# A change to a kernel

A Trainium2 kernel in raw Bass for eight cores. Each change is traced through the code before it is run; then its result is given, and at the end why.

## The inputs

From the reference program:

~~~python
D_MODEL = 1024
BATCH = 4
SEQ = 4096
DEPTH = 1
N_META = 16
CONV_WIDTH = D_MODEL
CONV_KERNEL = 31
POOL_WIDTH = D_MODEL
POOL_WINDOWS = (2, 4, 8, 16)
N_POOL_GROUPS = len(POOL_WINDOWS)
POOL_GROUP_DIM = POOL_WIDTH // N_POOL_GROUPS
N_BRANCHES = 2
D_FF = int(math.ceil(8 * D_MODEL / 3 / 256) * 256)
D_IN = 2 * CONV_WIDTH + POOL_WIDTH + N_BRANCHES * D_MODEL
RMS_EPS = 1e-6
LN_EPS = 1e-5
kernel_name = "hybrid_conv_pool_gated_encoder_block"
def setup_inputs(seed: int = 0) -> dict:
    key = jax.random.key(seed)
    ks = jax.random.split(key, 24)
    f32 = jnp.float32
    L, D = DEPTH, D_MODEL
    def nrm(k, shape, fan_in):
        return jax.random.normal(k, shape, f32) * (fan_in ** -0.5)
    def gain(k, shape):
        return 1.0 + 0.05 * jax.random.normal(k, shape, f32)
    return {
        "x": jax.random.normal(ks[0], (BATCH, SEQ, D), f32),
        "meta_tokens": jax.random.normal(ks[1], (N_META, D), f32),
        "g_mix": gain(ks[2], (L, D)),
        "w_in": nrm(ks[3], (L, D, D_IN), D),
        "b_gate": 0.02 * jax.random.normal(ks[4], (L, N_BRANCHES * D), f32),
        "w_dw": nrm(ks[5], (L, CONV_KERNEL, CONV_WIDTH), CONV_KERNEL),
        "b_dw": 0.02 * jax.random.normal(ks[6], (L, CONV_WIDTH), f32),
        "ln_g": gain(ks[7], (L, CONV_WIDTH)),
        "ln_b": 0.02 * jax.random.normal(ks[8], (L, CONV_WIDTH), f32),
        "w_conv_out": nrm(ks[9], (L, CONV_WIDTH, D), CONV_WIDTH),
        "w_pool": nrm(ks[10], (L, N_POOL_GROUPS, POOL_GROUP_DIM, POOL_GROUP_DIM), POOL_GROUP_DIM),
        "pool_scale": gain(ks[11], (L, POOL_WIDTH)),
        "w_pool_out": nrm(ks[12], (L, POOL_WIDTH, D), POOL_WIDTH),
        "w_o": nrm(ks[13], (L, D, D), D),
        "g_ffn": gain(ks[14], (L, D)),
        "w_ffn_gate": nrm(ks[15], (L, D, D_FF), D),
        "w_ffn_up": nrm(ks[16], (L, D, D_FF), D),
        "w_ffn_down": nrm(ks[17], (L, D_FF, D), D_FF),
        "g_final": gain(ks[18], (D,)),
    }
~~~

## The kernel

This version passes the check below. Parts that the changes do not touch are left out, as marked.

~~~python
import collections
import numpy as np
import concourse.bass as bass
import concourse.mybir as mybir
from concourse.bass_utils import run_bass_kernel_spmd
F32 = mybir.dt.float32
BF16 = mybir.dt.bfloat16
ALU = mybir.AluOpType
AF = mybir.ActivationFunctionType
D = 1024
KC = 8
SEQ = 4096
BATCH = 4
NMETA = 16
DFF = 2816
NFC = DFF // 128
NCORES = 8
TOK = 2048
TT = 512
NB = TOK // TT
HALO = 15
NPC = 5
PW = 416
EXT = NPC * PW
HE = EXT // 2
HP = PW // 2
NG = 16
KW = 31
WINS = (2, 4, 8, 16)
RMS_EPS = 1e-6
LN_EPS = 1e-5
NSLOT = 9
NZT = 21
PIECES = ((0, 256), (256, 256), (512, 256), (768, 416), (1184, 448), (1632, 448))
NX = len(PIECES)
RW = TOK // 2 + 12
RWP = 1040
HALVES = ((0, 1024), (1024, 1024))
S_W = 1040
FD_PARTS = ((0, 0, TT), (1, 0, TT), (2, 0, TT), (3, 0, 256), (3, 256, 256))
(PC_BGA, PC_BGB, PC_PSC, PC_GMIX, PC_GFFN, PC_GFIN) = range(0, 48, 8)
PC_BDW, PC_LNG, PC_LNB = 48, 64, 80
PC_COLS = 96
START = """q00 q01 q03 q02 a00 a01 a02 a03 S0 q11 n00 q10 n01 a10 q12 q13 a11 a12 t00 a13 t02 S1 t01 q23 n10 t03
# ... lines 45 to 48 left out
REACH = {0: (HALO // 2 - 1, PIECES[0][1]), NX - 1: (0, HALO + TOK + 7 - PIECES[-1][0])}
def window_steps(c):
    return max(1, WINS[c // 2].bit_length() - 1 + (WINS[c // 2] > 2))
def rix(g):
    return g % 2 + (4 if g // 2 == KC - 1 else 2 * (g // 2 % 2))
class Plan:
# ... lines 55 to 68 left out
    def put(self, *name):
        self.order.append(name)
    def pump(self, n):
        for _ in range(n):
            if self.bg:
                self.step(self.bg.popleft())
# ... lines 75 to 106 left out
    def load(self, n=1):
        for _ in range(n):
            if self.nld < len(self.weights):
                self.put("ld", self.nld)
                self.nld += 1
    def release(self, *names):
        for n in names:
            self.freed.append(n)
            self.load()
# ... lines 116 to 150 left out
    def windows_done(self, c):
        while ("w", c, 1, window_steps(c) - 1) in self.bg:
            self.step(self.bg.popleft())
    def vg(self, c):
        for p in range(NPC):
            self.put("vg", c, p)
            if p == 2:
                self.put("ao", c, 0)
            self.pump(1)
        self.put("ao", c, 1)
        self.release(f"gate{c}", f"val{c}")
    def conv(self, c):
        self.windows_done(c)
        for g in (2 * c, 2 * c + 1):
            for h in range(2):
                self.put("cv", g, h)
            self.put("acc", g)
            self.pump(1)
            if g + 4 < NG:
                self.put("cw", g + 4)
    def ztile(self, key):
        i, by = self.zfree.popleft()
        self.z[key] = i
        self.zfrom[key] = by
        return i
# ... lines 176 to 188 left out
        self.ztile("po3")
# ... lines 190 to 249 left out
    def gate(self, n, c, b):
        self.ztile((n, c, b))
        self.put(n, c, b)
    def pooled(self, c, b):
        while not self.zfree:
            self.pump(1)
        self.gate("B", c, b)
        self.put("P", c, b)
        self.pump(1)
    def merge(self, c, b):
        self.put("C", c, b)
        for n in "AB":
            self.zfree.append((self.z[n, c, b], ("C", c, b)))
    def fold(self, g):
        for ki in range(2):
            for h in range(2):
                self.put("fold", g, ki, h)
        if g == 1:
            self.zfree.append((self.z["po3"], ("fold", 1, 1, 1)))
            self.release("wpl1", "po2")
        else:
            self.release(f"wpl{g}", f"po{2 * g}", f"po{2 * g + 1}")
        self.pump(2)
    def stage_ffn(self):
# ... lines 274 to 301 left out
                self.put("wfd", j - 2)
        for b in range(3):
            self.put("h2", b)
        for n in range(len(FD_PARTS)):
            for c in range(KC):
                self.put("fd", n, c)
                if c == 1 and n > 0:
                    self.put("sp", n - 1)
                if c == (4 if n == 4 else 3) and n > 0:
                    self.put("on", n - 1)
                    if n == 1:
                        self.put("h2", 3)
        self.put("sp", 4)
        self.put("on", 4)
    def tiles_of(self, name):
        k = name[0]
        if k == "t":
            return [(name, [f"pool{name[2]}"])]
        if k == "vg":
            return [(("gt",) + name[1:], [f"gate{name[1]}"]), (("vl",) + name[1:], [f"val{name[1]}"])]
        if k in "AB":
            return [(name, [f"g{k}{name[1]}"])]
        if k == "C":
            return [(name, [f"co{name[1]}"])]
        if k == "fold":
            g = name[1]
            return [(name, [f"wpl{g}", f"po{2 * g}", f"po{2 * g + 1}"])]
        if k == "lnst":
            return [(("lm", name[1]), []), (("lq", name[1]), [])]
        if k == "wo":
            return [(name, [f"wo{name[2]}"])]
        if k == "gu":
            return [(("fg",) + name[1:], [f"fg{name[1]}"]), (("fu",) + name[1:], [f"fu{name[1]}"])]
        if k in ("S", "cv", "P", "rs", "fd", "sp"):
            return [(name, [])]
        return []
    def count(self):
        self.nth = {}
        kinds = collections.Counter()
        self.tile, self.bank, self.before, self.final = {}, {}, {}, {}
        had = {}
        ring = 0
        for name in self.order:
            kinds[name[0]] += 1
            self.nth[name] = kinds[name[0]]
            for key, weights in self.tiles_of(name):
                self.tile[key] = len(self.tile) + 1
                for w in weights:
                    self.final[w] = self.tile[key]
                if key[0] in ("S", "rs", "sp") or key in (("lm", 0), ("lq", 0)):
                    continue
                self.bank[key] = ring % 6
                self.before[key] = had.get(ring % 6)
                had[ring % 6] = key
                ring += 1
        self.slot, self.loads = {}, {}
        used = collections.Counter()
        where = list(range(NSLOT)) + [None] * len(self.weights)
        for n, w in enumerate(self.weights):
            s = n if n < NSLOT else self.slot[self.freed[n - NSLOT]]
            used[s] += 1
            self.slot[w] = s
            self.loads[w] = 16 * used[s]
class Queue:
    def __init__(self, engine):
        self.engine = engine
        self.passed = {}
    def wait_ge(self, sem, value):
        if value > self.passed.get(id(sem), 0):
            self.passed[id(sem)] = value
            self.engine.wait_ge(sem, value)
def build_nc():
    nc = bass.Bass("TRN2", target_bir_lowering=False)
    plan = Plan()
    nth, tile, z = plan.nth, plan.tile, plan.z
    def din(name, shape, dt=F32):
        return nc.dram_tensor(name, list(shape), dt, kind="ExternalInput")
# ... lines 379 to 389 left out
    ic_d = din("invc", [128, 32])
    cw_d = din("cw", [NG, 128, 512])
    pm_d = din("pmask", [128, 128])
    out_d = nc.dram_tensor("out", [NB, 128, KC * TT], F32, kind="ExternalOutput")
    r_d = nc.dram_tensor("rd", [2 * NB, TT], F32, kind="Internal")
    h1_d = nc.dram_tensor("h1d", [NB, 128, KC * TT], F32, kind="Internal")
    a_d = nc.dram_tensor("ad", [KC, 128, 2, HE], BF16, kind="Internal")
    top = nc.sbuf_top
    cur = [(nc.sbuf_base + 63) // 64 * 64]
    def at(name, shape, dt, off):
        t = nc.alloc_sbuf_tensor_at(name, list(shape), dt, offset=off)
        assert off + int(np.prod(shape[1:])) * mybir.dt.size(dt) <= top, (name, off, top)
        return t
    def reserve(nbytes):
        off = cur[0]
        cur[0] += (nbytes + 63) // 64 * 64
        assert cur[0] <= top, (cur[0], top)
        return off
    def alloc(name, shape, dt):
        return at(name, shape, dt, reserve(int(np.prod(shape[1:])) * mybir.dt.size(dt)))
    pc = alloc("pc_s", [128, PC_COLS], F32)
    ones = alloc("ones_s", [128, 128], F32)
    invc = alloc("invc_s", [128, 32], F32)
# ... lines 413 to 417 left out
    oB = reserve(KC * EXT * 4)
# ... lines 419 to 421 left out
    oZ = reserve(NZT * 2048)
# ... lines 423 to 435 left out
    pmask = at("pmask_s", [128, 128], F32, oW + 8192)
# ... lines 437 to 448 left out
    po3 = at("po3t", [128, 1024], BF16, oZ + z["po3"] * 2048)
    h1b = [at(f"h1b{i}", [128, KC, TT], F32, o) for i, o in enumerate((oM, oM + 16384, oZ + 16384, oW))]
    sq1 = [at(f"sq1_{i}", [128, TT], F32, oZ + i * 2048) for i in range(3)]
    ac1 = [at(f"ac1_{i}", [128, TT], F32, oZ + 6144 + i * 2048) for i in range(2)]
    sgf = [at(f"sgf{i}", [128, TT], F32, oZ + 10240 + i * 2048) for i in range(3)]
    vT = at("vT", [128, KC, TOK], BF16, oA)
    foff = [oM + i * 4096 for i in range(8)] + [oW + i * 4096 for i in range(4)] + \
           [oB + i * 4096 for i in range(10)]
    fT = [at(f"fT{j}", [128, TOK], BF16, foff[j]) for j in range(NFC)]
    FDB = NFC * 128 * 2
    fdoff = [oB + 40960 + i * FDB for i in range(4)] + [oZ + 16384 + i * FDB for i in range(4)]
    rq = [at(f"rq{i}", [128, 128], F32, oZ + 38912 + i * 512) for i in range(2)]
    rb = at("rb", [128, TT], F32, oZ + 38912 + 1024)
    wfd = [at(f"wfd{c}", [128, NFC, 128], BF16, fdoff[c]) for c in range(KC)]
    h2b = [at(f"h2b{i}", [128, KC, TT], F32, o) for i, o in enumerate((oA, oA + 16384, oS))]
    ps = [nc.alloc_psum_tensor(f"ps{i}", [128, 512], F32) for i in range(8)]
    sem = nc.alloc_semaphore
    d_x = [sem(f"d_x{i}") for i in range(NX)]
    d_pc, d_invc, d_pmask, d_po3, d_out = (sem(f"d_{n}") for n in ("pc", "invc", "pmask", "po3", "out"))
    d_slot = [sem(f"d_slot{i}") for i in range(NSLOT)]
    d_cw = [sem(f"d_cw{i}") for i in range(4)]
    d_ad = [sem(f"d_ad{i}") for i in range(4)]
# ... lines 471 to 473 left out
    d_h1 = [sem(f"d_h1{b}") for b in range(NB)]
    d_fd = [sem(f"d_fd{c}") for c in range(KC)]
    d_h2 = [sem(f"d_h2{i}") for i in range(3)]
    d_r = [sem("d_rstore"), sem("d_rload")]
    t_done = sem("t_done")
    a_sqx, a_rstd, a_psb, a_sg, a_conv, a_tanh, a_ln, a_silu, a_weff, a_sqh, a_rsh, a_gate, a_sqo, a_rso, a_take = (
        sem(f"a_{n}") for n in ("sqx", "rstd", "psb", "sg", "conv", "tanh", "ln", "silu", "weff", "sqh", "rsh", "gate",
                                "sqo", "rso", "take"))
    v_const, v_sqx, v_u, v_hb, v_win, v_a, v_acc, v_ln, v_weff, v_pool, v_merge, v_h1, v_v, v_f, v_h2, v_sumo, v_out = (
        sem(f"v_{n}") for n in ("const", "sqx", "u", "hb", "win", "a", "acc", "ln", "weff", "pool", "merge", "h1", "v",
                                "f", "h2", "sumo", "out"))
    g_sub, g_wps, g_sumh = (sem(f"g_{n}") for n in ("sub", "wps", "sumh"))
    e_rms, e_ln = eps[:, 0:1], eps[:, 1:2]
    def pcc(col, c):
        return pc[:, col + c:col + c + 1]
    def par(ap):
        return ap.rearrange("p (e x) -> p e x", e=2)
    def alt(ap):
        return ap.rearrange("p (x e) -> p e x", e=2)
    def w(name, k):
        return (po3 if name == "po3" else slot[plan.slot[name]])[:, k * 128:(k + 1) * 128]
    def wps(g, km):
        return slot[plan.slot[f"wpl{g}"]][:, km * 512:km * 512 + 256]
    def bank(key):
        if key in (("lm", 0), ("lq", 0)):
            return ps[6 if key[0] == "lm" else 7]
        return ps[plan.bank[key]]
    def normed(p, i):
        return 4 * nth["n", p, i // 4] - 3 + i % 4
    def full(p):
        return 4 * max(nth["n", p, 0], nth["n", p, 1])
    def adds_x(p, i):
        return nth["a", p, i] + sum(1 for q in (("q", 0, 2), ("q", 0, 3)) if plan.order.index(q) < plan.order.index(("a", p, i)))
    def squares_x(p, h):
        return nth["q", p, h] - sum(1 for q in (("q", 0, 2), ("q", 0, 3)) if plan.order.index(q) < plan.order.index(("q", p, h)))
    def reach(p):
        lo, hi = REACH.get(p, (0, PIECES[p][1]))
        return lo, hi, hi - lo
    W_AT = {}
# ... lines 513 to 516 left out
    def windows(c):
        return W_AT["w", c, 1, window_steps(c) - 1]
    def ln_at(h, g):
        n = 4
        for t in plan.order:
            if t[0] == "ln":
                n += (2 if t == ("ln", 1, 0) else 0) + (1 if t[2] in far(t[1]) else 2)
                if t == ("ln", h, g):
                    return n
    def far(h):
        return [g for g in range(NG) if (g % 3 if h else g % 2)]
    LN_ALL = max(ln_at(1, g) for g in range(NG))
    def sumh(b, c):
        return 7 * b + c
    def sumo(n, c):
        return 7 * n + c
    def acc_at(g, h, s):
        return 2 * g - 1 + s if g < NG - 2 else 2 * (NG - 3) + 4 * (g - NG + 2) + 2 * h + s + 1
    ACC_ALL = acc_at(NG - 1, 1, 1)
# ... lines 536 to 560 left out
            return v_f, nth[("gu",) + key[1:]]
        if k == "fd":
            return v_h2, nth[key]
    TANH = {}
    for t in plan.order:
        if t[0] in "AB":
            TANH[t] = len(TANH) + 1
    def z_free(key):
        by = plan.zfrom[key]
        if by is None:
            return v_acc, ACC_ALL
        if by[0] == "C":
            return v_merge, 2 * nth[by]
        if by[0] == "ln":
            return v_ln, ln_at(1, NG - 1) if by[1] else ln_at(0, NG - 1)
        if by[0] == "lncopy":
            return v_ln, ln_at(0, NG - 1) + 2
        return t_done, tile[by]
    def u_cols(b):
        x0 = (HALO + b % 2) // 2 + (b // 2) * TT
        return lambda k: uT[:, k, 1 - b % 2, x0:x0 + TT]
    def tensor(e):
        q = Queue(e)
        def empty(key):
            if plan.before[key] is not None:
                s, v = freed(plan.before[key])
                q.wait_ge(s, v)
        def loaded(name):
            if name == "po3":
                q.wait_ge(d_po3, 16)
            else:
                q.wait_ge(d_slot[plan.slot[name]], plan.loads[name])
        def chain(out, pairs):
            for i, (lhsT, rhs) in enumerate(pairs):
                m = e.matmul(out, lhsT=lhsT, rhs=rhs, start=i == 0, stop=i == len(pairs) - 1)
            m.then_inc(t_done, 1)
        def chain_of(out, pair):
            for i in range(KC):
                lhsT, rhs = pair(i)
                m = e.matmul(out, lhsT=lhsT, rhs=rhs, start=i == 0, stop=i == KC - 1)
            m.then_inc(t_done, 1)
        for t in plan.order:
# ... lines 603 to 616 left out
                def pair(i):
                    q.wait_ge(v_u, normed(p, i))
                    return w(f"pool{c}", i), uT[:, i, :, (o + lo) // 2:(o + hi) // 2]
# ... lines 620 to 649 left out
                def pair(i):
                    q.wait_ge(a_weff if c < 4 else v_weff, i + 1)
                    return weff[:, i, c * 128:(c + 1) * 128], mT[:, i, b % 2, (b // 2) * TT:(b // 2 + 1) * TT]
# ... lines 653 to 657 left out
                def pair(i):
                    q.wait_ge(d_rg[b // 2][i], 32)
                    return w(f"co{c}", i), actT[i][b]
# ... lines 661 to 683 left out
                def pair(i):
                    q.wait_ge(v_merge, 2 * nth["C", i, b])
                    return w(f"wo{c}", i), mrg[i][b]
# ... lines 687 to 693 left out
            elif k == "gu":
                _, j, b = t
                tok = slice(b * TT, (b + 1) * TT)
                for key, name in ((("fg", j, b), f"fg{j}"), (("fu", j, b), f"fu{j}")):
                    loaded(name)
                    empty(key)
                    def pair(i):
                        q.wait_ge(v_v, KC * b + i + 1)
                        return w(name, i), vT[:, i, tok]
                    chain_of(bank(key)[:], pair)
            elif k == "fd":
                _, n, c = t
                b, o, m = FD_PARTS[n]
                q.wait_ge(d_fd[c], 16)
                q.wait_ge(v_f, nth["gu", NFC - 1, b])
                empty(t)
                chain(bank(t)[:, 0:m], [(wfd[c][:, j, :], fT[j][:, b * TT + o:b * TT + o + m]) for j in range(NFC)])
            elif k == "sp":
                n = t[1]
                m = FD_PARTS[n][2]
                if n < 4:
                    q.wait_ge(v_sumo, sumo(n, 7))
                    q.wait_ge(a_rso, max(2 * n - 1, 0))
                    for j in range(4):
                        i = e.matmul(ps[6][32 * j:32 * j + 32, 0:m // 4], lhsT=ones[:, 0:32],
                                     rhs=ac1[n % 2][:, j * m // 4:(j + 1) * m // 4], start=True, stop=True,
                                     tile_position=(0, 32 * j))
                    i.then_inc(t_done, 1)
                else:
                    q.wait_ge(a_rso, 2 * n - 1)
                    q.wait_ge(v_sumo, sumo(n, 6))
                    e.matmul(ps[6][:, 0:m], lhsT=ones[:], rhs=ac1[n % 2][:, 0:m], start=True, stop=False)
                    q.wait_ge(a_sqo, KC * len(FD_PARTS))
                    e.matmul(ps[6][:, 0:m], lhsT=ones[:], rhs=sq1[(KC - 1) % 3][:, 0:m], start=False,
                             stop=True).then_inc(t_done, 1)
    def scalar(e):
        q = Queue(e)
        def act(out, in_, func, bias=None, scale=1.0):
            if bias is None:
                return e.activation(out=out, in_=in_, func=func, scale=scale)
            return e.activation(out=out, in_=in_, func=func, scale=scale, bias=bias)
        q.wait_ge(v_const, 3)
        act(warm[:], e_rms, AF.Ln, bias=e_rms)
        for t in plan.order:
            k = t[0]
            if k == "q":
                _, p, h = t
                if p > 0 or h < 2:
                    o, n = PIECES[p]
                    q.wait_ge(d_x[p], 16)
                    act(sqx[:, 2 * h:2 * h + 2, o:o + n], xb[p][:, 2 * h:2 * h + 2, :], AF.Square).then_inc(a_sqx, 1)
            elif k == "S":
                p = t[1]
# ... lines 747 to 813 left out
                        q.wait_ge(t_done, tile["rs", b - 2])
# ... lines 815 to 831 left out
            elif k == "gu":
# ... lines 833 to 835 left out
                if nth[t] > 3:
                    q.wait_ge(v_f, nth[t] - 3)
                act(sgf[(nth[t] - 1) % 3][:], bank(key)[:], AF.Silu).then_inc(a_gate, 1)
            elif k == "fd":
                _, n, c = t
                b, o, m = FD_PARTS[n]
                q.wait_ge(v_h2, nth[t])
                if c == 0:
                    if n > 1:
                        q.wait_ge(t_done, tile["sp", n - 2])
                    out = ac1[n % 2]
                else:
                    if c > 3:
                        q.wait_ge(v_sumo, sumo(n, c - 3))
                    elif n > 0:
                        q.wait_ge(v_sumo, sumo(n - 1, {1: 7, 2: 5, 3: 6}[c]))
                    out = sq1[c % 3]
                act(out[:, 0:m], h2b[b % 3][:, c, o:o + m], AF.Square).then_inc(a_sqo, 1)
            elif k == "sp":
                n = t[1]
                m = FD_PARTS[n][2]
                q.wait_ge(t_done, tile[t])
                if n < 4:
                    if n > 0:
                        q.wait_ge(d_r[0], 16 * n)
                    act(rq[0][:, 0:m // 4], ps[6][:, 0:m // 4], AF.Ln, bias=e_rms).then_inc(a_rso, 1)
                    q.wait_ge(a_rso, 2 * n + 1)
                    act(rq[1][:, 0:m // 4], rq[0][:, 0:m // 4], AF.Exp, scale=-0.5).then_inc(a_rso, 1)
                else:
                    q.wait_ge(v_sumo, sumo(n, 6))
                    act(sq1[0][:, 0:m], ps[6][:, 0:m], AF.Ln, bias=e_rms).then_inc(a_rso, 1)
                    q.wait_ge(a_rso, 2 * n + 1)
                    q.wait_ge(v_out, KC * n)
                    act(ps[7][:, 0:m], sq1[0][:, 0:m], AF.Exp, scale=-0.5).then_inc(a_take, 1)
            elif k == "on":
                n = t[1]
                if n < 4:
                    m = FD_PARTS[n][2]
                    q.wait_ge(d_r[1], 16 * (n + 1))
                    if n > 0:
                        q.wait_ge(v_out, KC * n)
                    act(ps[7][:, 0:m], rb[:, 0:m], AF.Copy).then_inc(a_take, 1)
    def vector(e):
        q = Queue(e)
        def tt(out, a, b, op):
            return e.tensor_tensor(out=out, in0=a, in1=b, op=op)
        def stt(out, a, s, b, op0, op1):
            return e.scalar_tensor_tensor(out=out, in0=a, scalar=s, in1=b, op0=op0, op1=op1)
        e.memset(ones[:], 1.0 / D).then_inc(v_const, 1)
        e.memset(eps[:, 0:1], RMS_EPS).then_inc(v_const, 1)
        e.memset(eps[:, 1:2], LN_EPS).then_inc(v_const, 1)
        done = collections.Counter()
        used = [0, 0]
        def window(c, half, s):
# ... lines 890 to 895 left out
            own = alt(psb[c][:, HALO + t0:HALO + t0 + n])
            q.wait_ge(a_psb, nth["t", NX - 1 if half else 3, c])
            if wd == 2:
                tt(m, alt(psb[c][:, lo:lo + n]), own, ALU.subtract).then_inc(v_win, 1)
                done["win"] += 1
                return
# ... lines 902 to 922 left out
        for t in plan.order:
# ... lines 924 to 1038 left out
            elif k == "vn":
                _, b, c = t
                q.wait_ge(a_rsh, 2 * (b + 1))
                q.wait_ge(v_h1, nth["wo", b, c])
                stt(vT[:, c, b * TT:(b + 1) * TT], h1b[b][:, c, :], pcc(PC_GFFN, c), ps[7][:], ALU.mult,
                    ALU.mult).then_inc(v_v, 1)
            elif k == "gu":
                _, j, b = t
                key = ("fu", j, b)
                q.wait_ge(t_done, tile[key])
                q.wait_ge(a_gate, nth[t])
                if j < 12:
                    q.wait_ge(d_h1[(0, 1, 3)[j // 4]], 16)
                tt(fT[j][:, b * TT:(b + 1) * TT], bank(key)[:], sgf[(nth[t] - 1) % 3][:], ALU.mult).then_inc(v_f, 1)
            elif k == "fd":
                _, n, c = t
                b, o, m = FD_PARTS[n]
                x = h2b[b % 3][:, c, o:o + m]
                q.wait_ge(t_done, tile[t])
                q.wait_ge(d_h2[b % 3], 16 * (b // 3 + 1))
                tt(x, bank(t)[:, 0:m], x, ALU.add).then_inc(v_h2, 1)
                if c > 0 and (n, c) != (4, KC - 1):
                    a = ac1[n % 2][:, 0:m]
                    q.wait_ge(a_sqo, nth[t])
                    q.wait_ge(v_sumo, sumo(n, c - 1))
                    tt(a, a, sq1[c % 3][:, 0:m], ALU.add).then_inc(v_sumo, 1)
            elif k == "on":
                n = t[1]
                b, o, m = FD_PARTS[n]
                q.wait_ge(a_take, n + 1)
                q.wait_ge(v_h2, KC * (n + 1))
                for c in range(KC):
                    x = h2b[b % 3][:, c, o:o + m]
                    stt(x, x, pcc(PC_GFIN, c), ps[7][:, 0:m], ALU.mult, ALU.mult).then_inc(v_out, 1)
    def gpsimd(e):
        q = Queue(e)
        source = {}
        for c in range(KC):
# ... lines 1077 to 1083 left out
        for t in plan.order:
            k = t[0]
            if k == "x":
                p = t[1]
                if p:
                    o, n = PIECES[p]
                    e.dma_start(out=xb[p][:].rearrange("p k t -> p (k t)"),
                                in_=xp_d.ap()[:, KC * o:KC * (o + n)]).then_inc(d_x[p], 16)
            elif k == "ld":
                name = plan.weights[t[1]]
# ... lines 1094 to 1110 left out
                    q.wait_ge(t_done, tile["cv", g - 4, 1])
# ... lines 1112 to 1124 left out
            elif k == "sub":
                _, h, g = t
                d = d_sb[g][:, h * TT:(h + 1) * TT]
                q.wait_ge(v_ln, 1 if h == 0 else 2)
                e.tensor_tensor(out=d, in0=d, in1=zt[z["mean", h]][:], op=ALU.subtract).then_inc(g_sub, 1)
            elif k == "xr":
                b = t[1]
                if b == 0:
                    q.wait_ge(t_done, tile["P", 7, 3])
                    e.dma_start(out=h1b[0][:].rearrange("p k t -> p (k t)"), in_=xr_d.ap()[0]).then_inc(d_xr[0], 16)
            elif k == "wo":
                _, b, c = t
                if c > 0:
                    a = ac1[b % 2][:]
                    q.wait_ge(a_sqh, nth[t])
                    q.wait_ge(g_sumh, sumh(b, c - 1))
                    e.tensor_tensor(out=a, in0=a, in1=sq1[c % 3][:], op=ALU.add).then_inc(g_sumh, 1)
            elif k == "wfd":
                c = t[1]
                q.wait_ge(t_done, tile["wo", NB - 1, KC - 1])
                if c > 3:
                    q.wait_ge(d_h1[2], 16)
                e.dma_start(out=wfd[c][:].rearrange("p j m -> p (j m)"), in_=w_fd.ap()[c]).then_inc(d_fd[c], 16)
    def sync(e):
        q = Queue(e)
        e.dma_start(out=xb[0][:].rearrange("p k t -> p (k t)"), in_=xp_d.ap()[:, 0:KC * PIECES[0][1]]).then_inc(d_x[0], 16)
        e.dma_start(out=pc[:], in_=pc_d.ap()).then_inc(d_pc, 16)
        e.dma_start(out=invc[:], in_=ic_d.ap()).then_inc(d_invc, 16)
        for t in plan.order:
            k = t[0]
            if k == "setup":
                q.wait_ge(v_u, KC * NX)
                e.dma_start(out=pmask[:], in_=pm_d.ap()).then_inc(d_pmask, 16)
            elif k == "im":
                c = t[1]
                for h in range(2):
                    q.wait_ge(d_ad[2 * (c % 2) + h], 16 * (c // 2 + 1))
                if c == 1:
                    q.wait_ge(v_win, max(windows(6), windows(7)))
                elif c == KC - 1:
                    q.wait_ge(v_win, max(W_AT.values()))
                    for h in range(2):
                        q.wait_ge(d_ad[h], 16 * 4)
                for g in (2 * c, 2 * c + 1):
                    if 1 < c < KC - 1:
                        q.wait_ge(t_done, tile["cv", g - 4, 1])
# ... lines 1171 to 1175 left out
            elif k == "si":
                _, h, c = t
                q.wait_ge(a_silu, 2 * nth[t])
                for g in (2 * c, 2 * c + 1):
                    r0 = 64 * (g % 2)
                    e.dma_start(out=cell[c][r0:r0 + 64, :, h, 1, :], in_=actX[g][h]).then_inc(d_rg[h][c], 16)
            elif k == "xr":
# ... lines 1183 to 1185 left out
                if b:
                    q.wait_ge(t_done, tile["P", 7, 3])
                    if b == 2:
                        q.wait_ge(v_merge, 2 * nth["C", 7, 3])
                    e.dma_start(out=h1b[b][:].rearrange("p k t -> p (k t)"), in_=xr_d.ap()[b]).then_inc(d_xr[b], 16)
            elif k == "vn":
                _, b, c = t
                if c == KC - 1:
                    q.wait_ge(v_v, KC * (b + 1))
                    e.dma_start(out=h1_d.ap()[b], in_=h1b[b][:].rearrange("p k t -> p (k t)")).then_inc(d_h1[b], 16)
            elif k == "h2":
                b = t[1]
                q.wait_ge(d_h1[b], 16)
                q.wait_ge(t_done, tile["fu", NFC - 1, 3])
                if b == 3:
                    q.wait_ge(d_out, 16)
                e.dma_start(out=h2b[b % 3][:].rearrange("p k t -> p (k t)"), in_=h1_d.ap()[b]).then_inc(d_h2[b % 3], 16)
            elif k == "sp":
                n = t[1]
                m = FD_PARTS[n][2]
                if n < 4:
                    q.wait_ge(a_rso, 2 * n + 2)
                    e.dma_start(out=r_d.ap()[n:n + 1, 0:m].rearrange("o (j m) -> (o j) m", j=4),
                                in_=rq[1][0::32, 0:m // 4]).then_inc(d_r[0], 16)
                    q.wait_ge(d_r[0], 16 * (n + 1))
                    if n > 0:
                        q.wait_ge(a_take, n)
                    e.dma_start(out=rb[:, 0:m], in_=bass.AP(r_d, n * TT, [[0, 128], [1, m]])).then_inc(d_r[1], 16)
            elif k == "on":
                n = t[1]
                b, o, m = FD_PARTS[n]
                if m == TT:
                    q.wait_ge(v_out, KC * (n + 1))
                    e.dma_start(out=out_d.ap()[b], in_=h2b[b % 3][:].rearrange("p k t -> p (k t)")).then_inc(d_out, 16)
                else:
                    for c in range(0, KC, 2):
                        q.wait_ge(v_out, KC * n + c + 2)
                        e.dma_start(out=out_d.ap()[b].rearrange("p (k t) -> p k t", k=KC)[:, c:c + 2, o:o + m],
                                    in_=h2b[b % 3][:, c:c + 2, o:o + m]).then_inc(d_out, 16)
        q.wait_ge(d_out, 16 * (3 + 2 * 4))
    with nc.Block() as block:
        block.tensor(tensor)
        block.scalar(scalar)
# ... lines 1229 to 1232 left out
def _cols(wm, n):
    k = wm.shape[0] // 128
    return np.ascontiguousarray(wm.reshape(k, 128, n, 128).transpose(2, 1, 0, 3)).reshape(n, 128, k * 128)
def _host_inputs(inputs):
# ... lines 1237 to 1239 left out
    def arr(name):
        return np.asarray(inputs[name], f32)[0]
    def fm(v):
        return np.asarray(v, f32).reshape(KC, 128).T
    pc = np.zeros((128, PC_COLS), f32)
# ... lines 1245 to 1257 left out
    pmask = np.zeros((128, 128), f32)
    pmask[0::2, 0::2] = 1.0 / D
    pmask[1::2, 1::2] = 1.0 / D
    T = SEQ + NMETA
    w_pool = arr("w_pool")
    shared = {
# ... lines 1264 to 1269 left out
        "w_ffn_gate": _cols(arr("w_ffn_gate"), NFC),
        "w_ffn_up": _cols(arr("w_ffn_up"), NFC),
        "w_ffn_down": _cols(arr("w_ffn_down"), 8),
        "pc": pc, "pmask": pmask, "cw": cw.reshape(NG, 128, 512),
    }
    maps = []
    for core in range(NCORES):
# ... lines 1277 to 1283 left out
        invc = np.zeros((128, 32), f32)
# ... lines 1285 to 1300 left out
        maps.append(m)
    return maps
def _gather(results, core):
    o = np.asarray(results[core]["out"]).reshape(2, 2, 128, KC, TT)
    return o.transpose(0, 4, 1, 3, 2).reshape(TOK, D)
_NC_CACHE = {}
def kernel(**inputs):
    maps = _host_inputs(inputs)
    if "nc" not in _NC_CACHE:
        _NC_CACHE["nc"] = build_nc()
    nc = _NC_CACHE["nc"]
    res = run_bass_kernel_spmd(nc, maps, core_ids=list(range(NCORES)))
    out = np.empty((BATCH, SEQ, D), np.float32)
    for core in range(NCORES):
        b, half = core // 2, core % 2
        out[b, half * TOK:(half + 1) * TOK] = _gather(res.results, core)
    return out
~~~

## The check

Each version is built for the chip and then run in the instruction-level simulator with its race detector on. The run must end, and the outputs must be finite and agree with the reference within bounds. A version can fail by a data race, a semaphore race, a deadlock, NaN or inf, wrong values, a read of memory that it has not written, or a refusal by the build. The simulator fills memory that was never written with NaN and refuses most reads of bytes that still belong to an earlier tile.

## Change 1, to the kernel above

~~~diff
--- before.py
+++ after.py
@@ -37,7 +37,12 @@
 RWP = 1040
 HALVES = ((0, 1024), (1024, 1024))
 S_W = 1040
-FD_PARTS = ((0, 0, TT), (1, 0, TT), (2, 0, TT), (3, 0, 256), (3, 256, 256))
+LT = 128
+LO = TT - LT
+FD_PARTS = ((0, 0, TT), (1, 0, TT), (2, 0, TT), (3, 0, LO))
+NP = len(FD_PARTS)
+TMW = 256
+NTM = D // TMW
 (PC_BGA, PC_BGB, PC_PSC, PC_GMIX, PC_GFFN, PC_GFIN) = range(0, 48, 8)
 PC_BDW, PC_LNG, PC_LNB = 48, 64, 80
 PC_COLS = 96
@@ -302,17 +307,24 @@
                 self.put("wfd", j - 2)
         for b in range(3):
             self.put("h2", b)
-        for n in range(len(FD_PARTS)):
+        self.put("lastw",)
+        for n in range(NP):
             for c in range(KC):
                 self.put("fd", n, c)
                 if c == 1 and n > 0:
                     self.put("sp", n - 1)
-                if c == (4 if n == 4 else 3) and n > 0:
+                if c == 3 and n > 0:
                     self.put("on", n - 1)
                     if n == 1:
                         self.put("h2", 3)
-        self.put("sp", 4)
-        self.put("on", 4)
+        for i in range(NTM):
+            self.put("tm", i)
+            if i == 0:
+                self.put("sp", NP - 1)
+            if i < NTM - 1:
+                self.put("pr", i)
+        self.put("pr", NTM - 1)
+        self.put("fin",)
     def tiles_of(self, name):
         k = name[0]
         if k == "t":
@@ -332,7 +344,7 @@
             return [(name, [f"wo{name[2]}"])]
         if k == "gu":
             return [(("fg",) + name[1:], [f"fg{name[1]}"]), (("fu",) + name[1:], [f"fu{name[1]}"])]
-        if k in ("S", "cv", "P", "rs", "fd", "sp"):
+        if k in ("S", "cv", "P", "rs", "fd", "sp", "tm"):
             return [(name, [])]
         return []
     def count(self):
@@ -390,7 +402,10 @@
     ic_d = din("invc", [128, 32])
     cw_d = din("cw", [NG, 128, 512])
     pm_d = din("pmask", [128, 128])
-    out_d = nc.dram_tensor("out", [NB, 128, KC * TT], F32, kind="ExternalOutput")
+    gf_d = din("gfin", [1, D])
+    out_d = nc.dram_tensor("out", [NB - 1, 128, KC * TT], F32, kind="ExternalOutput")
+    oute_d = nc.dram_tensor("out_e", [128, KC * LO], F32, kind="ExternalOutput")
+    outt_d = nc.dram_tensor("out_t", [LT, D], F32, kind="ExternalOutput")
     r_d = nc.dram_tensor("rd", [2 * NB, TT], F32, kind="Internal")
     h1_d = nc.dram_tensor("h1d", [NB, 128, KC * TT], F32, kind="Internal")
     a_d = nc.dram_tensor("ad", [KC, 128, 2, HE], BF16, kind="Internal")
@@ -460,11 +475,19 @@
     rq = [at(f"rq{i}", [128, 128], F32, oZ + 38912 + i * 512) for i in range(2)]
     rb = at("rb", [128, TT], F32, oZ + 38912 + 1024)
     wfd = [at(f"wfd{c}", [128, NFC, 128], BF16, fdoff[c]) for c in range(KC)]
+    wfd4 = [at(f"wfdq{i}", [128, 4, NFC, 128], BF16, fdoff[4 * i]) for i in range(2)]
+    xt = [at("xt0", [LT, 3 * TMW], F32, oB + 63488), at("xt1", [LT, TMW], F32, oZ + 41984)]
+    gt = at("gt", [LT, D], F32, oZ + 10240)
+    tst = at("tst", [LT, NTM, 6], F32, oZ + 14336)
+    tmv = at("tmv", [LT, 2], F32, oZ + 14464)
+    tb = at("tb", [LT, 1], F32, oZ + 14496)
+    tl = at("tl", [LT, 1], F32, oZ + 14528)
+    tr = at("tr", [LT, 1], F32, oZ + 14560)
     h2b = [at(f"h2b{i}", [128, KC, TT], F32, o) for i, o in enumerate((oA, oA + 16384, oS))]
     ps = [nc.alloc_psum_tensor(f"ps{i}", [128, 512], F32) for i in range(8)]
     sem = nc.alloc_semaphore
     d_x = [sem(f"d_x{i}") for i in range(NX)]
-    d_pc, d_invc, d_pmask, d_po3, d_out = (sem(f"d_{n}") for n in ("pc", "invc", "pmask", "po3", "out"))
+    d_pc, d_invc, d_pmask, d_po3, d_out, d_xt, d_gt = (sem(f"d_{n}") for n in ("pc", "invc", "pmask", "po3", "out", "xt", "gt"))
     d_slot = [sem(f"d_slot{i}") for i in range(NSLOT)]
     d_cw = [sem(f"d_cw{i}") for i in range(4)]
     d_ad = [sem(f"d_ad{i}") for i in range(4)]
@@ -476,13 +499,13 @@
     d_h2 = [sem(f"d_h2{i}") for i in range(3)]
     d_r = [sem("d_rstore"), sem("d_rload")]
     t_done = sem("t_done")
-    a_sqx, a_rstd, a_psb, a_sg, a_conv, a_tanh, a_ln, a_silu, a_weff, a_sqh, a_rsh, a_gate, a_sqo, a_rso, a_take = (
+    a_sqx, a_rstd, a_psb, a_sg, a_conv, a_tanh, a_ln, a_silu, a_weff, a_sqh, a_rsh, a_gate, a_sqo, a_rso, a_take, a_tr, a_tm = (
         sem(f"a_{n}") for n in ("sqx", "rstd", "psb", "sg", "conv", "tanh", "ln", "silu", "weff", "sqh", "rsh", "gate",
-                                "sqo", "rso", "take"))
-    v_const, v_sqx, v_u, v_hb, v_win, v_a, v_acc, v_ln, v_weff, v_pool, v_merge, v_h1, v_v, v_f, v_h2, v_sumo, v_out = (
+                                "sqo", "rso", "take", "tr", "tm"))
+    v_const, v_sqx, v_u, v_hb, v_win, v_a, v_acc, v_ln, v_weff, v_pool, v_merge, v_h1, v_v, v_f, v_h2, v_sumo, v_out, v_tm, v_tmo = (
         sem(f"v_{n}") for n in ("const", "sqx", "u", "hb", "win", "a", "acc", "ln", "weff", "pool", "merge", "h1", "v",
-                                "f", "h2", "sumo", "out"))
-    g_sub, g_wps, g_sumh = (sem(f"g_{n}") for n in ("sub", "wps", "sumh"))
+                                "f", "h2", "sumo", "out", "tm", "tmo"))
+    g_sub, g_wps, g_sumh, g_tm = (sem(f"g_{n}") for n in ("sub", "wps", "sumh", "tm"))
     e_rms, e_ln = eps[:, 0:1], eps[:, 1:2]
     def pcc(col, c):
         return pc[:, col + c:col + c + 1]
@@ -528,6 +551,8 @@
     LN_ALL = max(ln_at(1, g) for g in range(NG))
     def sumh(b, c):
         return 7 * b + c
+    def xt_at(i):
+        return xt[0][:, i * TMW:(i + 1) * TMW] if i < 3 else xt[1][:]
     def sumo(n, c):
         return 7 * n + c
     def acc_at(g, h, s):
@@ -561,6 +586,8 @@
             return v_f, nth[("gu",) + key[1:]]
         if k == "fd":
             return v_h2, nth[key]
+        if k == "tm":
+            return v_tm, 2 * key[1] + 1
     TANH = {}
     for t in plan.order:
         if t[0] in "AB":
@@ -711,21 +738,22 @@
             elif k == "sp":
                 n = t[1]
                 m = FD_PARTS[n][2]
-                if n < 4:
-                    q.wait_ge(v_sumo, sumo(n, 7))
-                    q.wait_ge(a_rso, max(2 * n - 1, 0))
+                q.wait_ge(v_sumo, sumo(n, 7))
+                q.wait_ge(a_rso, max(2 * n - 1, 0))
+                if n < NP - 1:
                     for j in range(4):
                         i = e.matmul(ps[6][32 * j:32 * j + 32, 0:m // 4], lhsT=ones[:, 0:32],
                                      rhs=ac1[n % 2][:, j * m // 4:(j + 1) * m // 4], start=True, stop=True,
                                      tile_position=(0, 32 * j))
                     i.then_inc(t_done, 1)
                 else:
-                    q.wait_ge(a_rso, 2 * n - 1)
-                    q.wait_ge(v_sumo, sumo(n, 6))
-                    e.matmul(ps[6][:, 0:m], lhsT=ones[:], rhs=ac1[n % 2][:, 0:m], start=True, stop=False)
-                    q.wait_ge(a_sqo, KC * len(FD_PARTS))
-                    e.matmul(ps[6][:, 0:m], lhsT=ones[:], rhs=sq1[(KC - 1) % 3][:, 0:m], start=False,
-                             stop=True).then_inc(t_done, 1)
+                    chain(ps[6][:, 0:m], [(ones[:], ac1[n % 2][:, 0:m])])
+            elif k == "tm":
+                i = t[1]
+                empty(t)
+                wide = wfd4[i // 2][:, 2 * (i % 2):2 * (i % 2) + 2]
+                chain(bank(t)[:, 0:TMW].rearrange("p (c m) -> p c m", c=2),
+                      [(fT[j][:, 3 * TT + LO:4 * TT], wide[:, :, j, :]) for j in range(NFC)])
     def scalar(e):
         q = Queue(e)
         def act(out, in_, func, bias=None, scale=1.0):
@@ -855,32 +883,45 @@
                 n = t[1]
                 m = FD_PARTS[n][2]
                 q.wait_ge(t_done, tile[t])
-                if n < 4:
+                if n < NP - 1:
                     if n > 0:
                         q.wait_ge(d_r[0], 16 * n)
                     act(rq[0][:, 0:m // 4], ps[6][:, 0:m // 4], AF.Ln, bias=e_rms).then_inc(a_rso, 1)
                     q.wait_ge(a_rso, 2 * n + 1)
                     act(rq[1][:, 0:m // 4], rq[0][:, 0:m // 4], AF.Exp, scale=-0.5).then_inc(a_rso, 1)
                 else:
-                    q.wait_ge(v_sumo, sumo(n, 6))
                     act(sq1[0][:, 0:m], ps[6][:, 0:m], AF.Ln, bias=e_rms).then_inc(a_rso, 1)
                     q.wait_ge(a_rso, 2 * n + 1)
                     q.wait_ge(v_out, KC * n)
                     act(ps[7][:, 0:m], sq1[0][:, 0:m], AF.Exp, scale=-0.5).then_inc(a_take, 1)
             elif k == "on":
                 n = t[1]
-                if n < 4:
-                    m = FD_PARTS[n][2]
-                    q.wait_ge(d_r[1], 16 * (n + 1))
-                    if n > 0:
-                        q.wait_ge(v_out, KC * n)
-                    act(ps[7][:, 0:m], rb[:, 0:m], AF.Copy).then_inc(a_take, 1)
+                m = FD_PARTS[n][2]
+                q.wait_ge(d_r[1], 16 * (n + 1))
+                if n > 0:
+                    q.wait_ge(v_out, KC * n)
+                act(ps[7][:, 0:m], rb[:, 0:m], AF.Copy).then_inc(a_take, 1)
+            elif k == "fin":
+                q.wait_ge(v_tm, 2 * NTM + 2)
+                act(tl[:], tmv[:, 1:2], AF.Ln, bias=tb[:]).then_inc(a_tr, 1)
+                q.wait_ge(a_tr, 1)
+                act(tr[:], tl[:], AF.Exp, scale=-0.5).then_inc(a_tr, 1)
+                q.wait_ge(a_tr, 2)
+                for i in range(2):
+                    q.wait_ge(g_tm, i + 1)
+                    act(xt_at(i), xt_at(i), AF.Copy, scale=tr[:]).then_inc(a_tm, 1)
     def vector(e):
         q = Queue(e)
         def tt(out, a, b, op):
             return e.tensor_tensor(out=out, in0=a, in1=b, op=op)
         def stt(out, a, s, b, op0, op1):
             return e.scalar_tensor_tensor(out=out, in0=a, scalar=s, in1=b, op0=op0, op1=op1)
+        def add_square(n, c):
+            m = FD_PARTS[n][2]
+            a = ac1[n % 2][:, 0:m]
+            q.wait_ge(a_sqo, nth["fd", n, c])
+            q.wait_ge(v_sumo, sumo(n, c - 1))
+            tt(a, a, sq1[c % 3][:, 0:m], ALU.add).then_inc(v_sumo, 1)
         e.memset(ones[:], 1.0 / D).then_inc(v_const, 1)
         e.memset(eps[:, 0:1], RMS_EPS).then_inc(v_const, 1)
         e.memset(eps[:, 1:2], LN_EPS).then_inc(v_const, 1)
@@ -1057,11 +1098,10 @@
                 q.wait_ge(t_done, tile[t])
                 q.wait_ge(d_h2[b % 3], 16 * (b // 3 + 1))
                 tt(x, bank(t)[:, 0:m], x, ALU.add).then_inc(v_h2, 1)
-                if c > 0 and (n, c) != (4, KC - 1):
-                    a = ac1[n % 2][:, 0:m]
-                    q.wait_ge(a_sqo, nth[t])
-                    q.wait_ge(v_sumo, sumo(n, c - 1))
-                    tt(a, a, sq1[c % 3][:, 0:m], ALU.add).then_inc(v_sumo, 1)
+                if c == 0 and n > 0:
+                    add_square(n - 1, KC - 1)
+                elif c > 1:
+                    add_square(n, c - 1)
             elif k == "on":
                 n = t[1]
                 b, o, m = FD_PARTS[n]
@@ -1070,6 +1110,33 @@
                 for c in range(KC):
                     x = h2b[b % 3][:, c, o:o + m]
                     stt(x, x, pcc(PC_GFIN, c), ps[7][:, 0:m], ALU.mult, ALU.mult).then_inc(v_out, 1)
+            elif k == "tm":
+                i = t[1]
+                if i == 0:
+                    add_square(NP - 1, KC - 1)
+                    q.wait_ge(d_xt, 128)
+                q.wait_ge(t_done, tile[t])
+                tt(xt_at(i), bank(t)[:, 0:TMW], xt_at(i), ALU.add).then_inc(v_tm, 1)
+                q.wait_ge(v_tm, 2 * i + 1)
+                e.bn_stats(out=tst[:, i, :], in_=xt_at(i)).then_inc(v_tm, 1)
+                if i == NTM - 1:
+                    q.wait_ge(v_tm, 2 * NTM)
+                    e.bn_aggr(out=tmv[:], in_=tst[:].rearrange("p a b -> p (a b)")).then_inc(v_tm, 1)
+                    q.wait_ge(v_tm, 2 * NTM + 1)
+                    stt(tb[:], tmv[:, 0:1], tmv[:, 0:1], e_rms, ALU.mult, ALU.add).then_inc(v_tm, 1)
+            elif k == "pr":
+                i = t[1]
+                b, o, m = FD_PARTS[NP - 1]
+                q.wait_ge(a_take, NP)
+                q.wait_ge(v_h2, KC * NP)
+                for c in (2 * i, 2 * i + 1):
+                    x = h2b[b % 3][:, c, o:o + m]
+                    stt(x, x, pcc(PC_GFIN, c), ps[7][:, 0:m], ALU.mult, ALU.mult).then_inc(v_out, 1)
+            elif k == "fin":
+                q.wait_ge(d_gt, 16)
+                q.wait_ge(a_tr, 2)
+                for i in range(2, NTM):
+                    stt(xt_at(i), xt_at(i), tr[:], gt[:, i * TMW:(i + 1) * TMW], ALU.mult, ALU.mult).then_inc(v_tmo, 1)
     def gpsimd(e):
         q = Queue(e)
         source = {}
@@ -1145,6 +1212,13 @@
                 if c > 3:
                     q.wait_ge(d_h1[2], 16)
                 e.dma_start(out=wfd[c][:].rearrange("p j m -> p (j m)"), in_=w_fd.ap()[c]).then_inc(d_fd[c], 16)
+            elif k == "tm":
+                i = t[1]
+                if i < 2:
+                    q.wait_ge(d_gt, 16)
+                    q.wait_ge(v_tm, 2 * i + 2)
+                    e.tensor_tensor(out=xt_at(i), in0=xt_at(i), in1=gt[:, i * TMW:(i + 1) * TMW],
+                                    op=ALU.mult).then_inc(g_tm, 1)
     def sync(e):
         q = Queue(e)
         e.dma_start(out=xb[0][:].rearrange("p k t -> p (k t)"), in_=xp_d.ap()[:, 0:KC * PIECES[0][1]]).then_inc(d_x[0], 16)
@@ -1193,6 +1267,16 @@
                 if c == KC - 1:
                     q.wait_ge(v_v, KC * (b + 1))
                     e.dma_start(out=h1_d.ap()[b], in_=h1b[b][:].rearrange("p k t -> p (k t)")).then_inc(d_h1[b], 16)
+                if b == NB - 1:
+                    q.wait_ge(d_h1[b], 16)
+                    q.wait_ge(t_done, tile["wo", b, c])
+                    for k8 in range(KC):
+                        x = xt_at(k8 // 2)[:, k8 % 2 * 128:k8 % 2 * 128 + 128]
+                        src = bass.AP(h1_d, (b * 128 * KC + k8) * TT + LO, [[1, LT], [KC * TT, 128]])
+                        e.dma_start(out=x, in_=src, allow_slow_non_contiguous=True).then_inc(d_xt, 16)
+            elif k == "lastw":
+                q.wait_ge(v_f, NFC * NB)
+                e.dma_start(out=gt[:], in_=bass.AP(gf_d, 0, [[0, LT], [1, D]])).then_inc(d_gt, 16)
             elif k == "h2":
                 b = t[1]
                 q.wait_ge(d_h1[b], 16)
@@ -1203,7 +1287,7 @@
             elif k == "sp":
                 n = t[1]
                 m = FD_PARTS[n][2]
-                if n < 4:
+                if n < NP - 1:
                     q.wait_ge(a_rso, 2 * n + 2)
                     e.dma_start(out=r_d.ap()[n:n + 1, 0:m].rearrange("o (j m) -> (o j) m", j=4),
                                 in_=rq[1][0::32, 0:m // 4]).then_inc(d_r[0], 16)
@@ -1214,15 +1298,21 @@
             elif k == "on":
                 n = t[1]
                 b, o, m = FD_PARTS[n]
-                if m == TT:
-                    q.wait_ge(v_out, KC * (n + 1))
-                    e.dma_start(out=out_d.ap()[b], in_=h2b[b % 3][:].rearrange("p k t -> p (k t)")).then_inc(d_out, 16)
-                else:
-                    for c in range(0, KC, 2):
-                        q.wait_ge(v_out, KC * n + c + 2)
-                        e.dma_start(out=out_d.ap()[b].rearrange("p (k t) -> p k t", k=KC)[:, c:c + 2, o:o + m],
-                                    in_=h2b[b % 3][:, c:c + 2, o:o + m]).then_inc(d_out, 16)
-        q.wait_ge(d_out, 16 * (3 + 2 * 4))
+                q.wait_ge(v_out, KC * (n + 1))
+                e.dma_start(out=out_d.ap()[b], in_=h2b[b % 3][:].rearrange("p k t -> p (k t)")).then_inc(d_out, 16)
+            elif k == "pr":
+                c = 2 * t[1]
+                b, o, m = FD_PARTS[NP - 1]
+                q.wait_ge(v_out, KC * (NP - 1) + c + 2)
+                e.dma_start(out=oute_d.ap().rearrange("p (k t) -> p k t", k=KC)[:, c:c + 2, :],
+                            in_=h2b[b % 3][:, c:c + 2, o:o + m]).then_inc(d_out, 16)
+            elif k == "fin":
+                q.wait_ge(a_tm, 2)
+                e.dma_start(out=outt_d.ap()[:, 0:2 * TMW], in_=xt[0][:, 0:2 * TMW]).then_inc(d_out, 16)
+                for i in range(2, NTM):
+                    q.wait_ge(v_tmo, i - 1)
+                    e.dma_start(out=outt_d.ap()[:, i * TMW:(i + 1) * TMW], in_=xt_at(i)).then_inc(d_out, 16)
+        q.wait_ge(d_out, 16 * (NP - 1 + KC // 2 + 1 + NTM - 2))
     with nc.Block() as block:
         block.tensor(tensor)
         block.scalar(scalar)
@@ -1270,6 +1360,7 @@
         "w_ffn_gate": _cols(arr("w_ffn_gate"), NFC),
         "w_ffn_up": _cols(arr("w_ffn_up"), NFC),
         "w_ffn_down": _cols(arr("w_ffn_down"), 8),
+        "gfin": np.asarray(inputs["g_final"], f32).reshape(1, D),
         "pc": pc, "pmask": pmask, "cw": cw.reshape(NG, 128, 512),
     }
     maps = []
@@ -1301,7 +1392,11 @@
         maps.append(m)
     return maps
 def _gather(results, core):
-    o = np.asarray(results[core]["out"]).reshape(2, 2, 128, KC, TT)
+    o = np.empty((NB, 128, KC, TT), np.float32)
+    o[:NB - 1] = np.asarray(results[core]["out"]).reshape(NB - 1, 128, KC, TT)
+    o[NB - 1, :, :, :LO] = np.asarray(results[core]["out_e"]).reshape(128, KC, LO)
+    o[NB - 1, :, :, LO:] = np.asarray(results[core]["out_t"]).reshape(LT, KC, 128).transpose(2, 1, 0)
+    o = o.reshape(2, 2, 128, KC, TT)
     return o.transpose(0, 4, 1, 3, 2).reshape(TOK, D)
 _NC_CACHE = {}
 def kernel(**inputs):
~~~

### Trace

1. The diff in order.
 - Constants: `FD_PARTS` becomes four parts; the last is `(3, 0, LO)` with LO = 384. New NP = 4, TMW = 256, NTM = 4.
 - Plan: adds `lastw`, `tm` 0..3, `pr` 0..3, `fin`; `sp 3` follows `tm 0`. `tm` becomes a tile.
 - DRAM: `gfin`, `out` with 3 blocks, `out_e`, `out_t`.
 - SBUF: `wfd4`, `xt`, `gt`, `tst`, `tmv`, `tb`, `tl`, `tr`.
 - Semaphores: `d_xt`, `d_gt`, `a_tr`, `a_tm`, `v_tm`, `v_tmo`, `g_tm`; helper `xt_at`; `freed` gains `tm`.
 - TensorE: `sp` reworked, `tm` added with the activations as stationary operand.
 - ScalarE: `sp`/`on` bounds, `fin` added.
 - VectorE: `add_square` deferred by one tile; `tm`, `pr`, `fin` added.
 - GpSimd: `tm` multiply for i < 2.
 - Sync: `vn` gains loads of `xt`; `lastw`, `pr`, `fin` added; final `d_out` count.
 - Host: `gfin` input, `_gather` reassembly.

2. Layout of the new buffers. The `wfd` tiles in oB take 4 × 5632 = 22528 bytes from oB+40960, ending at oB+63488. `xt0` is 768 × 4 = 3072 bytes there, ending at oB+66560, which equals KC*EXT*4 = 66560. In oZ the second four end at 38912, `rq` ends at 39936, `rb` at 41984, `xt1` at 43008 = 21 × 2048. Both fit. `gt` is oZ+10240..14336 over `sgf`; `lastw` waits `v_f` = 88, the last reader of `sgf`. `tst` takes 96 bytes to 14432, then `tmv`, `tb`, `tl`, `tr` are disjoint. No space fault here.

3. PSUM for `tm`. A `tm` output is 256 fp32, 1 KiB of one bank, on the six-bank ring. `empty` takes the earlier key, and `freed` gives `v_h2` for `fd` and `2*i+1` of `v_tm` for `tm`, the increment of the add that reads the bank. `ps[6]` and `ps[7]` are outside the ring. The moving operand is 2 × 128 columns and the stationary one 128 columns, so shapes agree. `wfd4` needs the eight weight loads, which the earlier `fd` waits `d_fd[c]` on the same queue established. Sound.

4. Deferred squares. Part 0: at `fd` c = 2, `add_square(0,1)` waits `a_sqo` ≥ 2 and `v_sumo` ≥ 0; at c = 7 it adds square 6, bringing `v_sumo` to 6. At part 1, c = 0, square 7 is added: 7. ScalarE at c = 4 waits `sumo(n,1)`, the add of square 1, made at c = 3: available before it is needed. At part n, c = 1..3 it waits `sumo(n-1,7)`, 5 and 6 below; all come by vector `fd n,0`. TensorE `sp n-1` follows `fd n,1`, and waits `sumo(n-1,7)`. The last part's square 7 is added at `tm 0`, before the bank wait, and `sp 3` needs 28 = 7·3+7. No cycle.

5. Sync `vn`, the new loads. The lines, with their nesting, are:
 `if c == KC - 1:` / `q.wait_ge(v_v, KC * (b + 1))` / `e.dma_start(out=h1_d.ap()[b], ...).then_inc(d_h1[b], 16)`
 and then, at the indentation of that first `if`,
 `if b == NB - 1:` / `q.wait_ge(d_h1[b], 16)` / `q.wait_ge(t_done, tile["wo", b, c])` / `for k8 in range(KC):` eight DMAs with `then_inc(d_xt, 16)`.
 Question: is the second block run only after the store of block 3? It is a sibling and not a child, so it runs for every c of b = 3.
 - b = 0, c = 7: the store is issued, the second block is skipped.
 - b = 3, c = 0: the first `if` is false. The second is true, and sync waits `d_h1[3]` ≥ 16.
 - b = 3, c = 7: this would issue the only printed DMA that increments `d_h1[3]`, and it is later on the same sync stream.

6. Does some order of the plan put c = 7 first? `stage_ffn` is partly left out. The printed lines still say: VectorE does one `v_v` increment per `vn` tile, and TensorE's `gu` pair waits `KC * b + i + 1` before reading `vT[:, i, tok]`. That count matches chunk i only when `vn` tiles are placed c = 0, 1, …, 7. The store too, with its wait of `v_v` at 8·(b+1) at c = 7, treats 7 as last. So ("vn",3,0) comes first.

7. Could `Queue.wait_ge` drop the wait? It skips only when the value does not exceed what was passed for that semaphore on that queue. `d_h1[3]` has not been waited for earlier on sync in any printed line; the `h2` step that does so comes later in the plan. The wait is emitted. Another increment of `d_h1[3]` is not printed; only this sync store writes `h1_d`. The `d_xt` numbers confirm the nesting: VectorE waits `d_xt` at 128 = 8 × 16, one round of eight loads, whereas eight trips would give 1024.

8. What the stop reaches. VectorE's `vn` for b = 3 needs `a_rsh` and `v_h1`, not sync, so `v_v` gets to 32, yet sync never issues that store. TensorE can begin `gu`; VectorE `gu` for j = 8..11 waits `d_h1[3]` ≥ 16 before writing `fT[j]`, and never passes. Then `v_f` stalls, ScalarE's `sgf` reuse stalls, TensorE's ring stalls, and sync's own `h2` and `lastw` steps are never reached. The Trainium skill's page on hangs lists an unsatisfiable set of semaphore waits as the usual cause of one.

9. Remaining places. GpSimd's multiply of `xt` 0 and 1 waits `v_tm` 2i+2, after bn_stats, and uses SBUF only. ScalarE `fin` reads `tmv` and `tb` after `v_tm` = 10, the last increments of the vector chain. `tb` = mean² + eps, added to the variance, gives the mean square. Final `d_out`: 3 + 4 + 1 + 2 = 10 DMAs, matching NP−1 + 4 + 1 + 2. `_gather` transposes `out_t` to (128, KC, LT), right. None of these is met before step 5.

10. Weighing. One fault is certain on every schedule: sync blocks at ("vn",3,0) on `d_h1[3]`, whose increment lies behind it on the same stream. Repeated writes of `xt` by further trips would only matter if that point were passed. The forecast is a run that never ends.

Verdict before the run: it deadlocks (chance of passing: 3 in 100).

### Result

The version deadlocked.

~~~text
DeadlockException: Deadlock detected!
simulate(): machine quiescent with 5 timeline(s) still parked — deadlock:
  Core 0: SP waits for an instruction of its own.
  Core 0: SP is stuck at I-9391 (EventSemaphore, just before kernel.py:1276): d_h13 (Sem159) is 0 and must be >= 16. SP I-9456 (DMACopy, kernel.py:1269) would add 16, but comes 65 instructions after this wait, on the same engine.
  Core 0: ACT is stuck at I-6929 (EventSemaphore, just before kernel.py:761): v_f (Sem204) is 32 and must be >= 33. DVE I-8248 (TensorTensor, kernel.py:916) would add 1, but comes 1 instruction after I-8247, where DVE is stuck; 55 more instructions would add to it.
  Core 0: PL is stuck at I-9097 (EventSemaphore, just before kernel.py:1165): t_done (Sem173) is 421 and must be >= 422. PE I-4291 (Matmult, kernel.py:627) would add 1, but comes 8 instructions after I-4283, where PE is stuck; 144 more instructions would add to it.
  Core 0: DVE is stuck at I-8247 (EventSemaphore, just before kernel.py:916): d_h13 (Sem159) is 0 and must be >= 16. SP I-9456 (DMACopy, kernel.py:1269) would add 16, but comes 65 instructions after I-9391, where SP is stuck.
  Core 0: PE is stuck at I-4283 (EventSemaphore, just before kernel.py:627): v_f (Sem204) is 32 and must be >= 33. DVE I-8248 (TensorTensor, kernel.py:916) would add 1, but comes 1 instruction after I-8247, where DVE is stuck; 55 more instructions would add to it.
~~~

## Why change 1 failed

Another version passed the same check. Against the failing version:

~~~diff
--- before.py
+++ after.py
@@ -470,12 +470,10 @@
     foff = [oM + i * 4096 for i in range(8)] + [oW + i * 4096 for i in range(4)] + \
            [oB + i * 4096 for i in range(10)]
     fT = [at(f"fT{j}", [128, TOK], BF16, foff[j]) for j in range(NFC)]
-    FDB = NFC * 128 * 2
-    fdoff = [oB + 40960 + i * FDB for i in range(4)] + [oZ + 16384 + i * FDB for i in range(4)]
     rq = [at(f"rq{i}", [128, 128], F32, oZ + 38912 + i * 512) for i in range(2)]
     rb = at("rb", [128, TT], F32, oZ + 38912 + 1024)
-    wfd = [at(f"wfd{c}", [128, NFC, 128], BF16, fdoff[c]) for c in range(KC)]
-    wfd4 = [at(f"wfdq{i}", [128, 4, NFC, 128], BF16, fdoff[4 * i]) for i in range(2)]
+    wfd4 = [at(f"wfd{i}", [128, 4, NFC, 128], BF16, o) for i, o in enumerate((oB + 40960, oZ + 16384))]
+    wfd = [wfd4[c // 4][:, c % 4] for c in range(KC)]
     xt = [at("xt0", [LT, 3 * TMW], F32, oB + 63488), at("xt1", [LT, TMW], F32, oZ + 41984)]
     gt = at("gt", [LT, D], F32, oZ + 10240)
     tst = at("tst", [LT, NTM, 6], F32, oZ + 14336)
@@ -1267,7 +1265,7 @@
                 if c == KC - 1:
                     q.wait_ge(v_v, KC * (b + 1))
                     e.dma_start(out=h1_d.ap()[b], in_=h1b[b][:].rearrange("p k t -> p (k t)")).then_inc(d_h1[b], 16)
-                if b == NB - 1:
+                if (b, c) == (NB - 1, KC - 1):
                     q.wait_ge(d_h1[b], 16)
                     q.wait_ge(t_done, tile["wo", b, c])
                     for k8 in range(KC):
~~~

The message says "SP waits for an instruction of its own". In Sync's `vn` branch the store that increments `d_h1[b]` stands under `if c == KC - 1:`, but the reload block stands beside it under `if b == NB - 1:`. The second condition is true at ("vn",3,0), so Sync waits `d_h1[3]` ≥ 16 seven tiles before it reaches the store.

The distance in the message fits. After the wait at I-9391, c = 0..6 each give one `t_done` wait and eight DMAs, 63 instructions. The `v_v` wait is the 64th and the store I-9456 the 65th. Meanwhile VectorE's `gu` for j = 0..7 over four blocks brings `v_f` to 32; j = 8 waits the same `d_h1[3]`, and the other engines stall behind it.

Hunk 2, `if (b, c) == (NB - 1, KC - 1):`, puts the wait after the store on the same stream, a cure. It also makes the loads one round of eight, so `d_xt` ends at the 128 that VectorE waits for.

The rule is in code and message: a stream cannot pass a wait whose only increment lies behind it. A chip would hang too (not run): the Trainium skill puts a DMA's semaphore wait on the issuing sequencer before dispatch, and lists unsatisfiable waits as a cause of hangs.

The trace in hindsight. The forecast was right, by the right cause: step 5 decided it, and step 8 foresaw the stop at j = 8. Step 4 is false where it says the add of square 1 is "made at c = 3": `elif c > 1: add_square(n, c - 1)` makes it at c = 2, as the same step says for part 0. Its conclusion stands. Step 3's "Sound" rests, for the weights, on the load waits alone; it does not test that the bytes read as `wfdq{i}` are written under the names `wfd{c}`. The run stopped earlier and leaves that open; hunk 1 makes the `wfd` tiles views of `wfd4`, and no run shown tests that hunk by itself. Step 6 infers the order of `vn` with `stage_ffn` partly left out; the 65 instructions settle it, and the message's only adder settles step 7's doubt about another increment. Step 7 is wrong that the `d_xt` numbers "confirm the nesting": the wait of 128 fits one round of loads, so it shows what was meant, while the nesting as written would give 1024. Step 8's "the usual cause" is too strong, since the page on hangs names unsatisfiable waits as one of three usual causes.

To carry over. When a reload is added beside a store inside a per-tile branch, run the first trip of the loop: a wait on the store's semaphore whose only increment is that store must come after the store if both are in the same engine's stream.
